# A change to a kernel

A Trainium2 kernel in raw Bass. Each change is traced through the code before it is run; then its result is given, and at the end why.

## The inputs

From the reference program:

~~~python
D_MODEL = 1024
BATCH = 1
SEQ = 256
DEPTH = 2
EPS = 1e-6
HEAD_DIM = 64
ROPE_THETA = 10000.0
BLOCK = 128
SWA_HEADS = 8
SWA_KV_HEADS = 2
SWA_WINDOW = BLOCK
DSA_HEADS = 8
DSA_KV_HEADS = 2
IDX_HEADS = 4
IDX_DIM = 64
DSA_TOPK = 256
RET_HEADS = 4
RET_KEY_DIM = 64
RET_VAL_DIM = 128
RET_CHUNK = 128
POOL_WINDOWS = (2, 4, 8, 16)
POOL_GROUP_DIM = 128
N_BRANCH = 4
BRANCH_WIDTH = 512
MEM_LEN = 256
X_HEADS = 4
X_HEAD_DIM = D_MODEL // X_HEADS
D_FF = (7 * D_MODEL) // 2
N_EXPERTS = 8
TOP_K = 2
IN_SIZES = (
    SWA_HEADS * HEAD_DIM, SWA_KV_HEADS * HEAD_DIM, SWA_KV_HEADS * HEAD_DIM,
    DSA_HEADS * HEAD_DIM, DSA_KV_HEADS * HEAD_DIM, DSA_KV_HEADS * HEAD_DIM,
    IDX_HEADS * IDX_DIM, IDX_DIM, IDX_HEADS,
    RET_HEADS * RET_KEY_DIM, RET_HEADS * RET_KEY_DIM, RET_HEADS * RET_VAL_DIM, RET_HEADS * RET_VAL_DIM,
    len(POOL_WINDOWS) * POOL_GROUP_DIM,
    N_BRANCH * D_MODEL,
)
D_IN = sum(IN_SIZES)
kernel_name = "hybrid_gated_parallel_mixer_block"
def setup_inputs(seed: int = 0) -> dict:
    key = jax.random.key(seed)
    ks = jax.random.split(key, 24)
    f32 = jnp.float32
    n_dense = (DEPTH + 1) // 2
    n_moe = DEPTH // 2
    n_pool = len(POOL_WINDOWS)
    xw = X_HEADS * X_HEAD_DIM
    def dense(k, shape, fan_in):
        return jax.random.normal(k, shape, f32) * (fan_in ** -0.5)
    def gain(k, shape, scale=0.02):
        return 1.0 + scale * jax.random.normal(k, shape, f32)
    return {
        "x": jax.random.normal(ks[0], (BATCH, SEQ, D_MODEL), f32),
        "mem": jax.random.normal(ks[1], (BATCH, MEM_LEN, D_MODEL), f32),
        "positions": jnp.arange(SEQ, dtype=jnp.int32)[None, :]
        + jax.random.randint(ks[2], (BATCH, 1), 0, 1024, dtype=jnp.int32),
        "norm_mix": gain(ks[3], (DEPTH, D_MODEL)),
        "w_in": dense(ks[4], (DEPTH, D_MODEL, D_IN), D_MODEL),
        "attn_sink": 0.5 * jax.random.normal(ks[5], (DEPTH, SWA_HEADS), f32),
        "w_branch": dense(ks[6], (DEPTH, N_BRANCH, BRANCH_WIDTH, D_MODEL), BRANCH_WIDTH),
        "w_out": dense(ks[7], (DEPTH, D_MODEL, D_MODEL), D_MODEL),
        "pool_w": dense(ks[8], (DEPTH, n_pool, POOL_GROUP_DIM, POOL_GROUP_DIM), POOL_GROUP_DIM),
        "pool_scale": gain(ks[9], (DEPTH, n_pool * POOL_GROUP_DIM), 0.1),
        "norm_cross": gain(ks[10], (DEPTH, D_MODEL)),
        "norm_mem": gain(ks[11], (DEPTH, D_MODEL)),
        "w_xq": dense(ks[12], (DEPTH, D_MODEL, xw), D_MODEL),
        "w_xkv": dense(ks[13], (DEPTH, D_MODEL, 2 * xw), D_MODEL),
        "w_xo": dense(ks[14], (DEPTH, xw, D_MODEL), xw),
        "norm_ffn": gain(ks[15], (DEPTH, D_MODEL)),
        "dense_w_gu": dense(ks[16], (n_dense, D_MODEL, 2 * D_FF), D_MODEL),
        "dense_w_down": dense(ks[17], (n_dense, D_FF, D_MODEL), D_FF),
        "router_w": dense(ks[18], (n_moe, D_MODEL, N_EXPERTS), D_MODEL),
        "moe_w_gu": dense(ks[19], (n_moe, N_EXPERTS, D_MODEL, 2 * D_FF), D_MODEL),
        "moe_w_down": dense(ks[20], (n_moe, N_EXPERTS, D_FF, D_MODEL), D_FF),
        "norm_final": gain(ks[21], (D_MODEL,)),
    }
def setup_inputs(seed=0):
    import zlib
    import numpy as np
    out = dict(_drawn_inputs(seed))
    spreads = {}
    factors = {'attn_sink': 4.372, 'norm_cross': 2.667, 'norm_final': 2.747}
    for name, (base, spread) in spreads.items():
        noise = np.random.default_rng([zlib.crc32(name.encode()), seed]).standard_normal(out[name].shape)
        drawn = base * np.exp(spread * noise) if base else spread * noise
        out[name] = __import__('jax').numpy.asarray(drawn.astype(out[name].dtype))
    for name, factor in factors.items():
        out[name] = (out[name] * factor).astype(out[name].dtype)
    return out
~~~

## The kernel

This version passes the check below. Parts that the changes do not touch are left out, as marked.

~~~python
import math
from contextlib import ExitStack
import numpy as np
import concourse.bass as bass
from concourse import mybir
F32 = mybir.dt.float32
F32R = mybir.dt.float32r
I32 = mybir.dt.int32
U32 = mybir.dt.uint32
ALU = mybir.AluOpType
ACT = mybir.ActivationFunctionType
AX = mybir.AxisListType
P = 128
# ... lines 14 to 31 left out
SPLIT_SLOTS = 3
UNIT = 512
# ... lines 34 to 42 left out
        for half in range(2):
# ... lines 44 to 54 left out
        self.sem, self.steps = sem, list(steps)
    def at(self, turn, step):
        return turn * len(self.steps) + (self.steps.index(step) + 1)
# ... lines 58 to 70 left out
def build(nc, x_in, mem_in, positions, norm_mix, w_in, attn_sink, w_branch, w_out, pool_w, pool_scale,
          norm_cross, norm_mem, w_xq, w_xkv, w_xo, norm_ffn, dense_w_gu, dense_w_down, router_w,
          moe_w_gu, moe_w_down, norm_final, out):
    DEPTH, D = norm_mix.shape
    T = x_in.shape[1]
    NT = T // P
    KD = D // P
    E, F = moe_w_down.shape[1], moe_w_down.shape[2]
    UNITS = F // UNIT
# ... lines 80 to 82 left out
    CH = {c.name: c for c in CHUNKS}
# ... lines 84 to 86 left out
    assert MIX_BLOCKS % CYCLE == 0 and FFN_BLOCKS % CYCLE == 0 and CYCLE == 2 * RAW_SLOTS == 2 * SPLIT_SLOTS
# ... lines 88 to 92 left out
    with ctx:
        def sb(name, shape, dt=F32):
            return ctx.enter_context(nc.sbuf_tensor(name, shape, dt))
        def sem(name):
            return ctx.enter_context(nc.semaphore(name))
# ... lines 98 to 103 left out
        w_hi = sb("w_hi", [P, SPLIT_SLOTS, 4, UNIT], F32R)
        w_lo = sb("w_lo", [P, SPLIT_SLOTS, 4, UNIT], F32R)
# ... lines 106 to 132 left out
        zeros = sb("zeros", [P, P], F32R)
# ... lines 134 to 136 left out
        pos_f = sb("pos_f", [P, NT])
# ... lines 138 to 180 left out
        y_sb = view(flat_heads, 2048, D)
        pick = view(flat_heads, 3072, NT, P)
        wpick = view(flat_heads, 3328, NT, P)
        wpick_t = view(flat_heads, 3584, NT, P)
# ... lines 185 to 203 left out
        bank = [ctx.enter_context(nc.psum_tensor(f"bank{i}", [P, 512], F32)) for i in range(8)]
        def acc(c, t):
            return bank[2 * c.parity + t]
        def small(name):
            return bank[4 + small_bank[name]]
# ... lines 209 to 217 left out
        block_used = sem("block_used")
# ... lines 219 to 232 left out
        ends_act = Signal(sem("ends_act"), ["sq", "root", "scaled"])
# ... lines 234 to 261 left out
        y_copied = Signal(sem("y_copied"), ["y"])
        pick_ready = Signal(sem("pick_ready"), ["pick", "weighted"])
        gather_full = Signal(sem("gather_full"), ["low", "high"])
        gather_hi = Signal(sem("gather_hi"), ["low", "high"])
        gather_lo = Signal(sem("gather_lo"), ["low", "high"])
        picks_full = Signal(sem("picks_full"), ["picks"])
        picks_copied = Signal(sem("picks_copied"), ["picks"])
        scatter_full = Signal(sem("scatter_full"), ["t0", "t1"])
        scatter_added = Signal(sem("scatter_added"), ["t0", "t1"])
        route_full = sem("route_full")
        route_dve = sem("route_dve")
        route_act = sem("route_act")
        routed = sem("routed")
        N_SMALL_LOADS = 10
        LAYER_6, MIX_6, FFN_6 = LAYER_BLOCKS // CYCLE, MIX_BLOCKS // CYCLE, FFN_BLOCKS // CYCLE
        def number(b):
            return b[0] * CYCLE + b[1]
        def slot(b):
            return b[1] % RAW_SLOTS
# ... lines 281 to 286 left out
        def plus(b, k):
            return (b[0], b[1] + k)
        def chunk_block(layer, c, i):
            return (layer * LAYER_6, c.first_block + i)
        def gu_block(base, u):
            return (base, 0) if isinstance(u, int) and u == 0 else (base + (u - 1), 4)
        def down_block(base, u):
            return (base, FFN_BLOCKS - 2) if isinstance(u, int) and u == UNITS - 1 else (base + (u + 1), 2)
        DENSE_BASE = MIX_6
        EXPERTS_BASE = LAYER_6 + MIX_6
        def job_base(j):
            return j * FFN_6 + EXPERTS_BASE
        def chunk_source(name, i, layer):
# ... lines 300 to 319 left out
            if name.startswith("gate"):
                branch, half = "ABCD".index(name[4]), int(name[5])
                return w1(w_in, 3908 + branch * 1024 + half * 512, 512)
            if name.startswith("up"):
                branch, half = "ABCD".index(name[2]), int(name[3])
                return w_branch[bass.ds(layer, 1), branch, :, half * 512:(half + 1) * 512].rearrange(
# ... lines 326 to 332 left out
        def down_source(w, e, unit, half):
            return w[bass.ds(e, 1), bass.ds(unit * UNIT, UNIT), half * 512:(half + 1) * 512].rearrange(
# ... lines 335 to 346 left out
        def used_at(b):
            return number(b) + (1 + SPLIT_SLOTS)
        def chunk_at(layer, name):
            return used_at((layer * LAYER_6, CH[name].last_block))
# ... lines 351 to 355 left out
        def _(sp):
# ... lines 357 to 368 left out
            start(sink_sb[:, :, :], attn_sink.rearrange("(a l) h -> a l h", a=1).broadcast_to([P, DEPTH, 8]))
            start(pw[:, :, :], pool_w[0].rearrange("g c d -> c g d"), pool_w_landed)
            def load_block(b, src, width=UNIT, alone=False):
                sp.wait_ge(lo_done, number(b) + 1)
# ... lines 373 to 375 left out
            def load_first_expert_block(b, src):
                if expert_slot(b) < RAW_SLOTS:
                    sp.wait_ge(lo_done, number(b) + 1)
# ... lines 379 to 381 left out
            def load_expert_block(b, src):
                sp.wait_ge(lo_done, number(b) + (1 + RAW_SLOTS - EXPERT_SLOTS))
                sp.dma_start(expert_raw[expert_slot(b)], src).then_inc(expert_landed[expert_slot(b)], 16)
            def load_gu(w, e, u, base, load):
                for j in range(4):
                    load(plus(gu_block(base, u), j), gu_source(w, e, u, j // 2, j % 2))
            def load_down(w, e, u, base, load):
                for j in range(2):
                    load(plus(down_block(base, u), j), down_source(w, e, u, j))
            def load_ffn(w_gu, w_down, e, base, load):
                load_gu(w_gu, e, 0, base, load)
                with sp.Fori(1, UNITS) as u:
                    load_gu(w_gu, e, u, base, load)
                    load_down(w_down, e, u - 1, base, load)
                load_down(w_down, e, UNITS - 1, base, load)
            with sp.Fori(0, DEPTH) as layer:
# ... lines 398 to 408 left out
                with sp.Else():
                    load_gu(moe_w_gu[0], 0, 0, job_base(0), load_first_expert_block)
                    for j in range(4):
                        b = plus(gu_block(job_base(0), 1), j)
                        (load_first_expert_block if j < 2 else load_expert_block)(b, gu_source(moe_w_gu[0], 0, 1, j // 2, j % 2))
                    load_down(moe_w_down[0], 0, 0, job_base(0), load_expert_block)
                    with sp.Fori(2, UNITS) as u:
                        load_gu(moe_w_gu[0], 0, u, job_base(0), load_expert_block)
                        load_down(moe_w_down[0], 0, u - 1, job_base(0), load_expert_block)
                    load_down(moe_w_down[0], 0, UNITS - 1, job_base(0), load_expert_block)
                    with sp.Fori(1, E) as e:
                        load_ffn(moe_w_gu[0], moe_w_down[0], e, job_base(e), load_expert_block)
# ... lines 421 to 423 left out
            with sp.If(n_more > 0):
                with sp.Fori(0, n_more) as k:
                    e = sp.value_load(route_i[0:1, bass.ds(k, 1)], min_val=0, max_val=E - 1)
                    load_ffn(moe_w_gu[0], moe_w_down[0], e, job_base(k + E), load_expert_block)
            sp.nop()
            sp.dma_start(final_gain, norm_final.rearrange("(a d) -> a d", a=1).broadcast_to([P, D])).then_inc(final_landed, 16)
# ... lines 430 to 434 left out
        def _(gp):
# ... lines 436 to 447 left out
            step(gp.memset(f32_of(zeros[:, :]), 0.0))
            step(gp.iota(work[:, :].bitcast(I32), pattern=[[1, T]], base=0, channel_multiplier=-1))
            settle()
            step(gp.affine_select(out=ident[:, :], in_=ident[:, :], compare_op=ALU.not_equal, fill=1.0, base=0,
                                  pattern=[[-1, P]], channel_multiplier=1))
            settle()
            gp.affine_select(out=triu[:, :], in_=ones[:, :], compare_op=ALU.is_gt, fill=0.0, base=0,
# ... lines 455 to 469 left out
            for g in range(4):
                for m, n in ((pool_m0, 144), (pool_m1, P)):
                    step(gp.affine_select(out=m[:, g, :], in_=m[:, g, :], compare_op=ALU.is_ge, fill=0.0,
                                          base=2 ** (g + 1) - 1, pattern=[[-1, n]], channel_multiplier=1))
# ... lines 474 to 494 left out
            def added(layer, name, t, out, a, b):
                gp.tensor_tensor(out, a, b, ALU.add).then_inc(rope_add.sem, 1)
# ... lines 497 to 514 left out
        def _(act):
            def hi(b, width=UNIT):
                act.wait_ge(raw_landed[slot(b)], landed_at(b))
                act.wait_ge(block_used, number(b) + 1)
                act.activation(w_hi[:, slot(b), :, 0:width], raw[:, slot(b), :, 0:width], ACT.Copy).then_inc(hi_done, 1)
            def expert_hi(b):
                act.wait_ge(expert_landed[expert_slot(b)], expert_landed_at(b))
                act.wait_ge(block_used, number(b) + 1)
                act.activation(w_hi[:, slot(b), :, :], expert_raw[expert_slot(b)], ACT.Copy).then_inc(hi_done, 1)
# ... lines 524 to 528 left out
            def norm(turn, sig, dve_sig, pre, src, dst):
# ... lines 530 to 534 left out
                act.activation(dst[:, 0, :], src[:, 0, :], ACT.Copy, scale=rs[:, 0:1]).then_inc(sig.sem, 1)
# ... lines 536 to 538 left out
            act.activation(rw_hi[:, :, :], rw[:, :, :], ACT.Copy).then_inc(setup_split, 1)
# ... lines 540 to 547 left out
            def split_scaled(layer, name, dst, pairs):
                act.wait_ge(small_full.sem, small_full.at(layer, name))
                for i, (k, col) in enumerate(pairs):
                    ins = act.activation(dst[:, 0, k, :], small(name)[:, i * T:(i + 1) * T], ACT.Copy, scale=gn[:, col:col + 1])
                ins.then_inc(act_hi.sem, 1)
            def split_rows(layer, name, dst, t):
                act.wait_ge(small_full.sem, small_full.at(layer, name))
                act.activation(dst[:, :, t * P:(t + 1) * P],
                                         small(name)[:, :].rearrange("p (k n) -> p k n", k=4), ACT.Copy).then_inc(act_hi.sem, 1)
            def split_pair(layer, name, dst, q):
                act.wait_ge(small_full.sem, small_full.at(layer, name))
                act.activation(dst[:, 0, 2 * q:2 * q + 2, :],
                                         small(name)[:, :].rearrange("p (k n) -> p k n", k=2), ACT.Copy).then_inc(act_hi.sem, 1)
            def copy_small(layer, name, dst, n):
                act.wait_ge(small_full.sem, small_full.at(layer, name))
                src = small(name)[:, 0:n * P].rearrange("p (k n) -> p k n", k=n)
                act.activation(dst, src, ACT.Copy).then_inc(bank_sem(name), 1)
            def evac_copy(layer, c, dst, func=ACT.Copy):
                act.wait_ge(block_used, chunk_at(layer, c.name))
# ... lines 567 to 594 left out
            def cross_exps(layer, t):
# ... lines 596 to 598 left out
                for i in range(2):
                    for j in range(2):
                        h = 2 * i + j
                        ins = act.activation(xs_scores[:, h, :], small(f"xs{t}{i}")[:, j * T:(j + 1) * T],
                                             ACT.Exp, bias=snm[:, h:h + 1], scale=0.0625, accum_out=ssum[:, h:h + 1])
                    ins.then_inc(bank_sem(f"xs{t}{i}"), 1)
# ... lines 605 to 607 left out
            def slot_work(layer, name):
                if name == "pu":
                    evac_copy(layer, CH[name], pu_rv)
                elif name == "idx":
                    for i in range(2):
                        act.wait_ge(small_full.sem, small_full.at(layer, f"pool{i}"))
                        (act.activation(pooled_t[:, 2 * i:2 * i + 2, :],
                                               small(f"pool{i}")[:, :].rearrange("p (g n) -> p g n", g=2), ACT.Copy)).then_inc(bank_sem(f"pool{i}"), 1)
# ... lines 616 to 679 left out
                elif name == "upB1":
                    for q in range(4):
                        split_pair(layer, f"m{q}", stat0, q)
                    for k in range(KD):
                        ins = act.activation(stat1[:, 0, k, :], memT[:, k, :], ACT.Copy, scale=gn[:, 16 + k:17 + k])
# ... lines 685 to 697 left out
                if name == "xkv2":
                    for q in range(4):
                        act.wait_ge(small_full.sem, small_full.at(layer, f"xq{q}"))
                        (act.activation(qT_x[:, 2 * q:2 * q + 2, :],
                                               small(f"xq{q}")[:, :].rearrange("p (k n) -> p k n", k=2), ACT.Copy)).then_inc(bank_sem(f"xq{q}"), 1)
# ... lines 703 to 708 left out
                    for q in range(4):
                        split_pair(layer, f"xt{q}", stat1, q)
                elif name == "xo1":
                    act.wait_ge(acc_free[1].sem, acc_free[1].at(layer, "xo1"))
# ... lines 713 to 719 stand in the diff
                def silu(u):
                    act.wait_ge(block_used, used_at(plus(gu_block(base, u), 1)))
                    if not (isinstance(u, int) and u == 0):
                        act.wait_ge(s_hid.sem, s_hid.at(first + (u - 1), "hid"))
                    for t in range(tiles):
                        ins = act.activation(silu_g[:, t, :], bank[t][:, :], ACT.Silu)
                    ins.then_inc(s_silu.sem, 1)
                def transposed(u):
                    act.wait_ge(s_tr.sem, s_tr.at(first + u, "tr"))
                    for t in range(tiles):
                        src = bank[(4 if kind == 0 else 2) + t][:, :].rearrange("p (k n) -> p k n", k=4)
                        ins = act.activation(stat1[:, 0, 0:4, t * P:(t + 1) * P], src, ACT.Copy)
                    ins.then_inc(s_hi.sem, 1)
                def body(u, last):
# ... lines 734 to 760 stand in the diff
                    for k in range(4):
                        col = 24 + 4 * i + k
# ... lines 763 to 768 stand in the diff
            with act.Fori(0, DEPTH) as layer:
                hi_chunk(layer, CHUNKS[0])
                act.wait_ge(layer_consts.sem, layer_consts.at(layer, "sinks"))
                act.wait_ge(setup_full, 5)
# ... lines 773 to 778 left out
                    slot_work(layer, c.name)
                with act.If(layer == 0):
                    feed_forward(DENSE_BASE, 0, 0)
                with act.Else():
# ... lines 783 to 799 stand in the diff
        def _(dve):
            def lo(b, width=UNIT):
                dve.wait_ge(hi_done, number(b) + 1)
                dve.tensor_tensor(w_lo[:, slot(b), :, 0:width], raw[:, slot(b), :, 0:width],
                                  f32_of(w_hi[:, slot(b), :, 0:width]), ALU.subtract).then_inc(lo_done, 1)
            def expert_lo(b):
                dve.wait_ge(hi_done, number(b) + 1)
# ... lines 807 to 827 left out
            link(dve.tensor_copy(pos_f[:, :], pos_i[:, :]))
            for t in range(NT):
                link(dve.tensor_scalar(ang[:, t, :], inv_freq, pos_f[:, t:t + 1], None, ALU.mult))
            link(dve.tensor_scalar(turns_i, ang, 1.0 / TWO_PI, None, ALU.mult))
            link(dve.tensor_copy(turns_f, turns_i))
            link(dve.scalar_tensor_tensor(out=red, in0=turns_f, scalar=-PI2_A, in1=ang, op0=ALU.mult, op1=ALU.add))
            link(dve.scalar_tensor_tensor(out=red, in0=turns_f, scalar=-PI2_B, in1=red, op0=ALU.mult, op1=ALU.add))
            link(dve.scalar_tensor_tensor(out=red, in0=turns_f, scalar=-PI2_C, in1=red, op0=ALU.mult, op1=ALU.add))
            def wrap(r):
                for op, edge, by in ((ALU.is_gt, math.pi, -TWO_PI), (ALU.is_lt, -math.pi, TWO_PI)):
                    link(dve.tensor_scalar(over, r, edge, by, op, ALU.mult))
                    link(dve.tensor_tensor(r, r, over, ALU.add))
                link(dve.tensor_scalar(r, r, 3.1415925, -3.1415925, ALU.min, ALU.max))
            link(dve.tensor_scalar(red2, red, math.pi / 2, None, ALU.add))
# ... lines 842 to 845 left out
            dve.tensor_copy(gains[:, :], bank[0][:, 0:72]).then_inc(setup_free, 1)
# ... lines 847 to 853 left out
            for q in range(4):
                dve.wait_ge(setup_full, q + 2)
                dve.tensor_copy(memT[:, 2 * q:2 * q + 2, :],
                                bank[4 + q][:, :].rearrange("p (k n) -> p k n", k=2)).then_inc(setup_free, 1)
# ... lines 858 to 879 left out
            def rotate(layer, name):
                c = CH[name]
                dve.wait_ge(block_used, chunk_at(layer, name))
                for t in range(NT):
# ... lines 884 to 888 left out
                    for dst_at, src_at, h in parts:
# ... lines 890 to 892 left out
                        dve.tensor_tensor(r2[:, :, 0, :], v[:, :, 1, :], nsin1[:, t:t + 1, :].broadcast_to([P, h, 32]),
                                          ALU.mult)
                        dve.tensor_tensor(r2[:, :, 1, :], v[:, :, 0, :], sin1[:, t:t + 1, :].broadcast_to([P, h, 32]),
                                          ALU.mult)
                        ins = dve.tensor_tensor(r1, src[:, src_at:src_at + h * 64].rearrange("p (h d) -> p h d", h=h),
                                                cos2[:, t:t + 1, :].broadcast_to([P, h, 64]), ALU.mult)
# ... lines 899 to 908 left out
            def select(layer, t):
# ... lines 910 to 914 left out
                for h in range(4):
                    if h == 0:
                        ins = dve.tensor_scalar(w, relu_sb[:, 0, 0:nk], iw[:, t, 0:1], None, ALU.mult)
                    else:
                        ins = dve.scalar_tensor_tensor(out=w, in0=relu_sb[:, h, 0:nk], scalar=iw[:, t, h:h + 1], in1=w,
                                                       op0=ALU.mult, op1=ALU.add)
                    ins.then_inc(weigh.sem, 1)
                    dve.wait_ge(weigh.sem, weigh.at(layer, f"{t} head{h}"))
                dve.tensor_tensor(w, w, causal, ALU.add).then_inc(rank.sem, 1)
# ... lines 924 to 937 left out
                dve.tensor_tensor(m, m, causal, ALU.add).then_inc(rank.sem, 1)
            def soft_start(layer, g):
# ... lines 940 to 952 left out
                for i in range(banks):
                    name = f"s_{g}_{i}"
                    dve.wait_ge(small_full.sem, small_full.at(layer, name))
                    (dve.tensor_tensor(scores[:, i * hn:(i + 1) * hn, 0:nk],
                                              small(name)[:, :].rearrange("p (h n) -> p h n", h=hn),
                                              mask.rearrange("p (a n) -> p a n", a=1).broadcast_to([P, hn, nk]),
                                              ALU.add)).then_inc(bank_sem(name), 1)
# ... lines 960 to 971 left out
            def soft_end(layer, g):
                sig = soft_dve[g]
                if g[0] == "a":
                    dve.wait_ge(soft_act[g].sem, soft_act[g].at(layer, "sink exp"))
                    dve.tensor_tensor(ssum[:, :], ssum[:, :], ses[:, :], ALU.add).then_inc(sig.sem, 1)
# ... lines 977 to 980 left out
            def soft_out(layer, g):
# ... lines 982 to 987 left out
                (dve.tensor_tensor(heads(dst, 8), heads(small(name)[:, :], 8),
                                          sinv[:, :].rearrange("p (h a) -> p h a", a=1).broadcast_to([P, 8, 64]),
                                          ALU.mult)).then_inc(bank_sem(name), 1)
            def gated(layer, name):
                branch, half, c = name[2], int(name[3]), CH[name]
                cols = slice(half * 512, (half + 1) * 512)
                dve.wait_ge(acc_free[CH[f"gate{branch}{half}"].parity].sem, acc_free[CH[f"gate{branch}{half}"].parity].at(layer, f"gate{branch}{half}"))
                dve.wait_ge(block_used, chunk_at(layer, name))
# ... lines 996 to 1000 left out
                if branch != "D":
                    dve.tensor_tensor(merged[:, :, cols], merged[:, :, cols], gate[:, :, :], ALU.add).then_inc(up_added.sem, 1)
            def residual(layer, name):
                c, half = CH[name], int(name[-1])
                dve.wait_ge(block_used, chunk_at(layer, name))
                for t in range(NT):
                    xs = x[:, t, half * 512:(half + 1) * 512]
                    ins = dve.tensor_tensor(xs, xs, acc(c, t)[:, :], ALU.add)
                ins.then_inc(acc_free[c.parity].sem, 1)
            def cross_start(layer, t):
                for i in range(2):
                    dve.wait_ge(small_full.sem, small_full.at(layer, f"xs{t}{i}"))
                    ins = dve.tensor_reduce(smx[:, 2 * i:2 * i + 2],
                                            small(f"xs{t}{i}")[:, :].rearrange("p (h n) -> p h n", h=2), AX.X, ALU.max)
# ... lines 1015 to 1017 left out
            def cross_inv(layer, t):
                dve.wait_ge(bank_sem(f"xs{t}1"), emptied_at(layer, f"xs{t}1"))
                dve.reciprocal(sinv[:, 4 * t:4 * t + 4], ssum[:, 0:4]).then_inc(xsoft_dve.sem, 1)
            def cross_out(layer, t):
                dve.wait_ge(xsoft_dve.sem, xsoft_dve.at(layer, f"inv{t}"))
                for i in range(2):
                    name = f"xo{t}{i}"
                    dve.wait_ge(small_full.sem, small_full.at(layer, name))
                    (dve.tensor_tensor(
                        tok[:, t, i * 512:(i + 1) * 512].rearrange("p (h n) -> p h n", h=2),
                        small(name)[:, :].rearrange("p (h n) -> p h n", h=2),
                        sinv[:, 4 * t + 2 * i:4 * t + 2 * i + 2].rearrange("p (h a) -> p h a", a=1).broadcast_to([P, 2, T]),
                        ALU.mult)).then_inc(bank_sem(name), 1)
            def slot_work(layer, name):
# ... lines 1032 to 1118 left out
                        split_pair(layer, f"xt{q}", stat1, q)
                elif name in ("xo0", "xo1"):
                    residual(layer, name)
                    if name == "xo1":
                        dve.wait_ge(acc_free[CH[name].parity].sem, acc_free[CH[name].parity].at(layer, name))
# ... lines 1124 to 1130 stand in the diff
                def hidden(u):
                    dve.wait_ge(s_silu.sem, s_silu.at(first + u, "silu"))
                    dve.wait_ge(block_used, used_at(plus(gu_block(base, u), 3)))
                    if not (isinstance(u, int) and u == 0):
                        dve.wait_ge(s_tr.sem, s_tr.at(first + (u - 1), "tr"))
                    for t in range(tiles):
                        ins = dve.tensor_tensor(hid[:, t, :], bank[tiles + t][:, :], silu_g[:, t, :], ALU.mult)
                    ins.then_inc(s_hid.sem, 1)
                def transposed(u):
                    dve.wait_ge(s_hi.sem, s_hi.at(first + u, "hi"))
                    for t in range(tiles):
                        cols = slice(t * P, (t + 1) * P)
                        src = bank[(4 if kind == 0 else 2) + t][:, :].rearrange("p (k n) -> p k n", k=4)
                        ins = dve.tensor_tensor(stat1[:, 1, 0:4, cols], src, f32_of(stat1[:, 0, 0:4, cols]), ALU.subtract)
                    ins.then_inc(s_lo.sem, 1)
                def add_half(u, half):
                    if kind:
                        return
                    dve.wait_ge(block_used, used_at(plus(down_block(base, u), half)))
                    for t in range(NT):
                        xs = x[:, t, half * 512:(half + 1) * 512]
                        ins = dve.tensor_tensor(xs, xs, bank[(6 if half == 0 else 4) + t][:, :], ALU.add)
                    ins.then_inc(ffn_acc.sem, 1)
                def body(u, last):
                    gu, dn = gu_block(base, u), down_block(base, u - 1)
# ... lines 1156 to 1163 stand in the diff
                    if not last:
                        low(gu_block(base, u + 1))
                    add_half(u - 1, 1)
# ... lines 1167 to 1183 stand in the diff
                ins.then_inc(pick_ready.sem, 1)
                for t in range(NT):
                    ins = dve.tensor_scalar(wpick[:, t, :], slots_iota[:, :], slot_of[:, t, bass.ds(j, 1)],
                                            gate_of[:, t, bass.ds(j, 1)], ALU.is_equal, ALU.mult)
                ins.then_inc(pick_ready.sem, 1)
            def gathered(j):
                for i, step in enumerate(("low", "high")):
                    dve.wait_ge(gather_hi.sem, gather_hi.at(j, step))
                    for k in range(4):
                        kt = 4 * i + k
                        ins = dve.scalar_tensor_tensor(out=stat0[:, 1, kt, 0:P], in0=bank[4 + i][:, k * P:(k + 1) * P],
                                                       scalar=gn[:, 24 + kt:25 + kt], in1=f32_of(stat0[:, 0, kt, 0:P]),
                                                       op0=ALU.mult, op1=ALU.subtract)
                    ins.then_inc(gather_lo.sem, 1)
            def route():
# ... lines 1199 to 1208 left out
                step(dve.tensor_copy(logits, bank[0][:, 0:16].rearrange("p (t e) -> p t e", t=NT)))
# ... lines 1210 to 1216 left out
                step(dve.tensor_scalar(w1c, rt_exp, 1.0, None, ALU.add))
                step(dve.reciprocal(w1c, w1c))
                step(dve.tensor_tensor(w2c, w1c, rt_exp, ALU.mult))
                for t in range(NT):
# ... lines 1221 to 1224 left out
                    step(dve.scalar_tensor_tensor(out=gates[:, t, :], in0=one2[:, t, :], scalar=w2c[:, t:t + 1],
                                                  in1=gates[:, t, :], op0=ALU.mult, op1=ALU.add))
                step(dve.tensor_tensor(member, one1, one2, ALU.add))
                assert made[0] == ROUTE_MEMBER, made
                dve.wait_ge(route_full, 2)
                step(dve.tensor_scalar(places, member, -NO_SLOT, NO_SLOT, ALU.mult, ALU.add))
                step(dve.tensor_tensor(places, places, bank[1][:, 0:16].rearrange("p (t e) -> p t e", t=NT), ALU.add))
# ... lines 1232 to 1235 left out
                step(dve.tensor_copy(count, bank[1][:, 16:24]))
                step(dve.tensor_scalar(over_e, count, float(P), None, ALU.is_gt))
                step(dve.tensor_copy(incl[:, 0:1], over_e[:, 0:1]))
                for e in range(1, 8):
                    step(dve.tensor_tensor(incl[:, e:e + 1], incl[:, e - 1:e], over_e[:, e:e + 1], ALU.add))
                step(dve.tensor_tensor(before, incl, over_e, ALU.subtract))
                for k in range(3):
# ... lines 1243 to 1246 left out
                    step(dve.tensor_scalar(none_k[:, k:k + 1], cnt_k[:, k:k + 1], -NO_SLOT, NO_SLOT, ALU.mult, ALU.add))
                    for t in range(NT):
                        step(dve.scalar_tensor_tensor(out=junk[:, t, :], in0=places[:, t, :], scalar=-float(P), in1=sel,
                                                      op0=ALU.add, op1=ALU.mult, accum_out=s_k[:, k, t:t + 1]))
                        step(dve.tensor_tensor(slot_of[:, t, E + k:E + k + 1], s_k[:, k, t:t + 1], none_k[:, k:k + 1], ALU.add))
# ... lines 1252 to 1256 left out
            with dve.Fori(0, DEPTH) as layer:
# ... lines 1258 to 1263 left out
                        lo_chunk(layer, after)
                    slot_work(layer, c.name)
                with dve.If(layer == 0):
                    feed_forward(DENSE_BASE, 0, 0)
                    take_layer_constants(1)
# ... lines 1269 to 1291 stand in the diff
            dve.wait_ge(final_landed, 16)
            for t, s in ((0, ends_act), (1, ends_dve)):
                dve.wait_ge(s.sem, s.at(1, "scaled"))
                dve.tensor_tensor(tok[:, t, :], tok[:, t, :], final_gain, ALU.mult).then_inc(final_rows, 1)
        @block.tensor
        def _(pe):
# ... lines 1298 to 1303 left out
            def consume(b, stationary, k0, dsts, n, first, last):
                pe.wait_ge(lo_done, number(b) + (1 + RAW_SLOTS))
                for t, dst in enumerate(dsts):
                    for kt in range(4):
                        ins = product(dst[:, 0:n], stationary, k0 + kt, slice(t * P, (t + 1) * P), b, kt, n,
                                      first and kt == 0, last and kt == 3)
                ins.then_inc(block_used, 1)
# ... lines 1311 to 1374 left out
            def cross_scores(layer, t):
                for i in range(2):
                    b = opened(layer, f"xs{t}{i}")
# ... lines 1378 to 1382 left out
            def cross_probs(layer, t):
                for i in range(2):
                    pe.wait_ge(bank_sem(f"xs{t}{i}"), emptied_at(layer, f"xs{t}{i}"))
# ... lines 1386 to 1536 left out
            def ready(layer, name):
                if name == "upD0":
                    pe.wait_ge(bank_sem("pooly1"), emptied_at(layer, "pooly1"))
                elif name == "upC0":
                    pe.wait_ge(bank_sem("tC1"), emptied_at(layer, "tC1"))
                elif name == "upA0":
# ... lines 1543 to 1549 stand in the diff
                    if not (isinstance(u, int) and u == 0):
                        pe.wait_ge((s_hid if which else s_silu).sem, (s_hid if which else s_silu).at(first + (u - 1), "hid" if which else "silu"))
                    gu = gu_block(base, u)
                    for i in range(2):
                        consume(plus(gu, 2 * which + i), stat0, 4 * i, [bank[tiles * which + t] for t in range(tiles)],
                                UNIT, i == 0, i == 1)
                def turn_hidden(u):
                    pe.wait_ge(s_hid.sem, s_hid.at(first + u, "hid"))
                    for t in range(tiles):
                        for k in range(4):
                            ins = pe.transpose(bank[(4 if kind == 0 else 2) + t][:, k * P:(k + 1) * P],
                                               hid[:, t, k * P:(k + 1) * P], ident[:, :])
                    ins.then_inc(s_tr.sem, 1)
                def down(u, guard):
                    pe.wait_ge(s_lo.sem, s_lo.at(first + u, "lo"))
                    dn = down_block(base, u)
                    for half in range(2):
                        if kind == 0:
                            if guard:
                                pe.wait_ge(ffn_acc.sem, ffn_acc.at(u - 1, f"half{half}"))
                            dsts = [bank[(6 if half == 0 else 4) + t] for t in range(NT)]
                            consume(plus(dn, half), stat1, 0, dsts, UNIT, True, True)
# ... lines 1572 to 1586 stand in the diff
                    up_half(u, 0)
                    if kind == 0:
                        pe.wait_ge(ffn_acc.sem, ffn_acc.at(u - 2, "half1"))
                    turn_hidden(u - 1)
                    up_half(u, 1)
                    down(u - 1, True)
# ... lines 1593 to 1599 stand in the diff
                    for k in range(4):
                        kt = 4 * i + k
                        for t in range(NT):
                            ins = pe.matmul(bank[4 + i][:, k * P:(k + 1) * P], tok[:, t, kt * P:(kt + 1) * P],
                                            pick[:, t, :], start=(t == 0), stop=(t == NT - 1))
                    ins.then_inc(gather_full.sem, 1)
            def turn_picks(j):
                pe.wait_ge(pick_ready.sem, pick_ready.at(j, "weighted"))
                for t in range(NT):
                    ins = pe.transpose(bank[3][:, t * P:(t + 1) * P], wpick[:, t, :], ident[:, :])
                ins.then_inc(picks_full.sem, 1)
            def scatter(j):
                pe.wait_ge(y_copied.sem, y_copied.at(j, "y"))
# ... lines 1613 to 1619 stand in the diff
            pe.wait_ge(inputs_landed, 16 * N_SMALL_LOADS)
            pe.wait_ge(consts_ready, 1)
            pe.transpose(bank[0][:, 0:72], gain_rows[0:72, :], ident[0:72, 0:72]).then_inc(setup_full, 1)
            pe.wait_ge(ends_act.sem, ends_act.at(0, "scaled"))
            pe.wait_ge(ends_dve.sem, ends_dve.at(0, "scaled"))
            for q in range(4):
                for i in range(4):
                    ins = pe.transpose(bank[4 + q][:, i * P:(i + 1) * P],
# ... lines 1628 to 1631 left out
            with pe.Fori(0, DEPTH) as layer:
# ... lines 1633 to 1641 left out
                with pe.If(layer == 0):
                    feed_forward(DENSE_BASE, 0, 0)
                with pe.Else():
                    for t in range(NT):
                        for k in range(KD):
                            tile = slice(t * P, (t + 1) * P)
                            dst = bank[0][:, 8 * t:8 * t + 8]
# ... lines 1649 to 1651 left out
                    ins.then_inc(route_full, 1)
                    pe.wait_ge(route_dve, ROUTE_MEMBER)
                    member = rt_area[:, 96:112].rearrange("p (t e) -> p t e", t=NT)
                    pe.matmul(bank[1][:, 0:8], triu[:, :], member[:, 0, :], start=True, stop=True)
                    pe.matmul(bank[1][:, 8:16], triu[:, :], member[:, 1, :], start=True, stop=False)
# ... lines 1657 to 1675 stand in the diff
        "moe_w_gu", "moe_w_down", "norm_final"]
def kernel(**inputs):
    import numpy as _np
    import concourse.bacc as _bacc
# ... lines 1680 to 1683 left out
    for name in _INS:
        a = _np.ascontiguousarray(inputs[name])
        arrays[f"in_{name}"] = a
        args.append(nc.dram_tensor(f"in_{name}", a.shape, _mybir.dt.from_np(a.dtype), kind="ExternalInput").ap())
    args.append(nc.dram_tensor("out_0", inputs["x"].shape, _mybir.dt.float32, kind="ExternalOutput").ap())
# ... lines 1689 to 1691 left out
~~~

## The check

Each version is built for the chip and then run in the instruction-level simulator with its race detector on. The run must end, and the outputs must be finite and agree with the reference within bounds. A version can fail by a data race, a semaphore race, a deadlock, NaN or inf, wrong values, a read of memory that it has not written, or a refusal by the build. The simulator fills memory that was never written with NaN and refuses most reads of bytes that still belong to an earlier tile.

## Change 1, to the kernel above

~~~diff
--- before.py
+++ after.py
@@ -713,7 +713,7 @@
                     norm(layer, norm_act, norm_dve, "ffn ", x, tok)
                     for q in range(4):
                         split_scaled(layer, f"f{q}", stat0, [(2 * q, 24 + 2 * q), (2 * q + 1, 25 + 2 * q)])
-            def feed_forward(base, first, kind):
+            def feed_forward(base, first, kind, job=None):
                 tiles = NT if kind == 0 else 1
                 s_tr, s_silu, s_hid, s_hi = ffn_tr[kind], ffn_silu[kind], ffn_hid[kind], ffn_hi[kind]
                 high = expert_hi if kind else hi
@@ -734,27 +734,32 @@
                     gu, dn = gu_block(base, u), down_block(base, u - 1)
                     high(plus(gu, 1))
                     high(plus(gu, 2))
+                    high(plus(gu, 3))
                     transposed(u - 1)
+                    high(dn)
                     silu(u)
-                    high(plus(gu, 3))
-                    high(dn)
                     high(plus(dn, 1))
                     if not last:
                         high(gu_block(base, u + 1))
                 gu = gu_block(base, 0)
-                for j in range(3):
+                high(gu)
+                if kind:
+                    rows_out(job)
+                for j in (1, 2):
                     high(plus(gu, j))
+                high(plus(gu, 3))
                 silu(0)
-                high(plus(gu, 3))
                 high(plus(gu, 4))
                 body(1, False)
+                if kind:
+                    picks(job)
                 with act.Fori(2, UNITS - 1) as u:
                     body(u, False)
                 body(UNITS - 1, True)
                 dn = down_block(base, UNITS - 1)
                 high(dn)
+                high(plus(dn, 1))
                 transposed(UNITS - 1)
-                high(plus(dn, 1))
             def gathered(j):
                 for i, step in enumerate(("low", "high")):
                     act.wait_ge(gather_full.sem, gather_full.at(j, step))
@@ -763,6 +768,11 @@
                         ins = act.activation(stat0[:, 0, 4 * i + k, 0:P], bank[4 + i][:, k * P:(k + 1) * P], ACT.Copy,
                                              scale=gn[:, col:col + 1])
                     ins.then_inc(gather_hi.sem, 1)
+            def rows_out(j):
+                act.wait_ge(block_used, number((job_base(j), 0)) + SPLIT_SLOTS)
+                for i in range(2):
+                    ins = act.activation(y_sb[:, i * 512:(i + 1) * 512], bank[6 + i][:, :], ACT.Copy)
+                ins.then_inc(y_copied.sem, 1)
             def picks(j):
                 act.wait_ge(picks_full.sem, picks_full.at(j, "picks"))
                 act.activation(wpick_t, bank[3][:, 0:T].rearrange("p (t n) -> p t n", t=NT), ACT.Copy).then_inc(picks_copied.sem, 1)
@@ -783,17 +793,12 @@
                     act.wait_ge(route_dve, ROUTE_DIFF)
                     act.activation(rt_exp, rt_diff, ACT.Exp).then_inc(route_act, 1)
                     gathered(0)
-                    picks(0)
                     act.wait_ge(routed, 1)
                     n_jobs = act.value_load(route_i[0:1, 3:4], min_val=0, max_val=3) + E
                     with act.Fori(0, n_jobs) as j:
-                        feed_forward(job_base(j), j * UNITS, 1)
-                        act.wait_ge(block_used, used_at(plus(down_block(job_base(j), UNITS - 1), 1)))
-                        for i in range(2):
-                            ins = act.activation(y_sb[:, i * 512:(i + 1) * 512], bank[6 + i][:, :], ACT.Copy)
-                        ins.then_inc(y_copied.sem, 1)
+                        feed_forward(job_base(j), j * UNITS, 1, j)
                         gathered(j + 1)
-                        picks(j + 1)
+                    rows_out(n_jobs)
                 act.nop()
             norm(1, ends_act, ends_dve, "", x, tok)
         @block.vector
@@ -1124,7 +1129,7 @@
                         norm(layer, norm_dve, norm_act, "ffn ", x, tok)
                         for q in range(4):
                             split_scaled(layer, f"f{q}", stat0, [(2 * q, 24 + 2 * q), (2 * q + 1, 25 + 2 * q)])
-            def feed_forward(base, first, kind):
+            def feed_forward(base, first, kind, job=None):
                 tiles = NT if kind == 0 else 1
                 s_tr, s_silu, s_hid, s_hi, s_lo = (s[kind] for s in (ffn_tr, ffn_silu, ffn_hid, ffn_hi, ffn_lo))
                 low = expert_lo if kind else lo
@@ -1156,8 +1161,8 @@
                     hidden(u - 1)
                     low(plus(gu, 1))
                     low(plus(gu, 2))
+                    low(plus(gu, 3))
                     transposed(u - 1)
-                    low(plus(gu, 3))
                     low(dn)
                     low(plus(dn, 1))
                     add_half(u - 1, 0)
@@ -1167,17 +1172,29 @@
                 gu = gu_block(base, 0)
                 for j in range(5):
                     low(plus(gu, j))
+                if kind:
+                    scattered(job)
                 body(1, False)
+                if kind:
+                    dve.wait_ge(picks_full.sem, picks_full.at(job, "picks"))
+                    pick_slots(job + 1)
                 with dve.Fori(2, UNITS - 1) as u:
                     body(u, False)
                 body(UNITS - 1, True)
                 dn = down_block(base, UNITS - 1)
                 hidden(UNITS - 1)
                 low(dn)
+                low(plus(dn, 1))
                 transposed(UNITS - 1)
-                low(plus(dn, 1))
                 add_half(UNITS - 1, 0)
                 add_half(UNITS - 1, 1)
+            def scattered(j):
+                for t in range(NT):
+                    dve.wait_ge(scatter_full.sem, scatter_full.at(j, f"t{t}"))
+                    for half in range(2):
+                        xs = x[:, t, half * 512:(half + 1) * 512]
+                        ins = dve.tensor_tensor(xs, xs, bank[(4 if t == 0 else 2) + half][:, :], ALU.add)
+                    ins.then_inc(scatter_added.sem, 1)
             def pick_slots(j):
                 for t in range(NT):
                     ins = dve.tensor_scalar(pick[:, t, :], slots_iota[:, :], slot_of[:, t, bass.ds(j, 1)], None, ALU.is_equal)
@@ -1269,23 +1286,16 @@
                     dve.wait_ge(ffn_acc.sem, ffn_acc.at(UNITS - 1, "half1"))
                 with dve.Else():
                     route()
+                    dve.memset(wpick_t, 0.0).then_inc(picks_copied.sem, 1)
                     pick_slots(0)
                     gathered(0)
                     dve.wait_ge(routed, 1)
                     n_jobs = dve.value_load(route_i[0:1, 3:4], min_val=0, max_val=3) + E
                     with dve.Fori(0, n_jobs) as j:
-                        feed_forward(job_base(j), j * UNITS, 1)
-                        dve.wait_ge(gather_full.sem, gather_full.at(j, "high"))
-                        dve.wait_ge(picks_full.sem, picks_full.at(j, "picks"))
-                        pick_slots(j + 1)
+                        feed_forward(job_base(j), j * UNITS, 1, j)
                         gathered(j + 1)
-                        for t in range(NT):
-                            dve.wait_ge(scatter_full.sem, scatter_full.at(j, f"t{t}"))
-                            for half in range(2):
-                                xs = x[:, t, half * 512:(half + 1) * 512]
-                                ins = dve.tensor_tensor(xs, xs, bank[2 * t + half][:, :], ALU.add)
-                            ins.then_inc(scatter_added.sem, 1)
-                    dve.wait_ge(scatter_added.sem, scatter_added.at(n_jobs - 1, "t1"))
+                    scattered(n_jobs)
+                    dve.wait_ge(scatter_added.sem, scatter_added.at(n_jobs, "t1"))
                     dve.memset(pos_f[:, :], 0.0)
                 dve.nop()
             norm(1, ends_dve, ends_act, "", x, tok)
@@ -1543,7 +1553,7 @@
                     pe.wait_ge(bank_sem("tA1"), emptied_at(layer, "tA1"))
                 elif name == "upB0":
                     pe.wait_ge(bank_sem("tB1"), emptied_at(layer, "tB1"))
-            def feed_forward(base, first, kind):
+            def feed_forward(base, first, kind, job=None):
                 tiles = NT if kind == 0 else 1
                 s_tr, s_silu, s_hid, s_lo = (s[kind] for s in (ffn_tr, ffn_silu, ffn_hid, ffn_lo))
                 def up_half(u, which):
@@ -1572,15 +1582,17 @@
                         else:
                             consume(plus(dn, half), stat1, 0, [bank[6 + half]], UNIT, False,
                                     isinstance(u, int) and u == UNITS - 1)
-                if kind:
-                    for half in range(2):
-                        pe.matmul(bank[6 + half][:, :], zeros[:, :],
-                                  zeros[:, :].rearrange("p (a n) -> p a n", a=1).broadcast_to([P, 4, P]),
-                                  start=True, stop=False)
                 up_half(0, 0)
                 up_half(0, 1)
+                if kind:
+                    scatter(job)
+                    open_sums()
                 up_half(1, 0)
+                if kind:
+                    pe.wait_ge(scatter_added.sem, scatter_added.at(job, "t1"))
                 turn_hidden(0)
+                if kind:
+                    turn_picks(job)
                 up_half(1, 1)
                 down(0, False)
                 with pe.Fori(2, UNITS) as u:
@@ -1593,7 +1605,14 @@
                 if kind == 0:
                     pe.wait_ge(ffn_acc.sem, ffn_acc.at(UNITS - 2, "half1"))
                 turn_hidden(UNITS - 1)
+                if kind:
+                    gather(job + 1)
                 down(UNITS - 1, True)
+            def open_sums(closed=False):
+                for half in range(2):
+                    pe.matmul(bank[6 + half][:, :], zeros[:, :],
+                              zeros[:, :].rearrange("p (a n) -> p a n", a=1).broadcast_to([P, 4, P]),
+                              start=True, stop=closed)
             def gather(j):
                 pe.wait_ge(pick_ready.sem, pick_ready.at(j, "pick"))
                 for i, step in enumerate(("low", "high")):
@@ -1613,7 +1632,7 @@
                 pe.wait_ge(picks_copied.sem, picks_copied.at(j, "picks"))
                 for t in range(NT):
                     for half in range(2):
-                        ins = pe.matmul(bank[2 * t + half][:, :], wpick_t[:, t, :], y_sb[:, half * 512:(half + 1) * 512],
+                        ins = pe.matmul(bank[(4 if t == 0 else 2) + half][:, :], wpick_t[:, t, :], y_sb[:, half * 512:(half + 1) * 512],
                                         start=True, stop=True)
                     ins.then_inc(scatter_full.sem, 1)
             pe.sem_inc(block_used, SPLIT_SLOTS)
@@ -1657,19 +1676,15 @@
                     pe.matmul(bank[1][:, 8:16], ones[:, :], member[:, 0, :], start=False, stop=True)
                     pe.matmul(bank[1][:, 16:24], ones[:, :], member[:, 0, :], start=True, stop=False)
                     pe.matmul(bank[1][:, 16:24], ones[:, :], member[:, 1, :], start=False, stop=True).then_inc(route_full, 1)
+                    open_sums(closed=True)
                     gather(0)
-                    turn_picks(0)
-                    pe.wait_ge(gather_lo.sem, gather_lo.at(0, "high"))
                     pe.wait_ge(routed, 1)
                     n_jobs = pe.value_load(route_i[0:1, 3:4], min_val=0, max_val=3) + E
                     with pe.Fori(0, n_jobs) as j:
-                        feed_forward(job_base(j), j * UNITS, 1)
-                        gather(j + 1)
-                        scatter(j)
-                        for t in range(NT):
-                            pe.wait_ge(scatter_added.sem, scatter_added.at(j, f"t{t}"))
-                        turn_picks(j + 1)
-                        pe.wait_ge(gather_lo.sem, gather_lo.at(j + 1, "high"))
+                        pe.wait_ge(gather_lo.sem, gather_lo.at(j, "high"))
+                        feed_forward(job_base(j), j * UNITS, 1, j)
+                    pe.wait_ge(gather_lo.sem, gather_lo.at(n_jobs, "high"))
+                    scatter(n_jobs)
                 pe.nop()
 _INS = ["x", "mem", "positions", "norm_mix", "w_in", "attn_sink", "w_branch", "w_out", "pool_w", "pool_scale",
         "norm_cross", "norm_mem", "w_xq", "w_xkv", "w_xo", "norm_ffn", "dense_w_gu", "dense_w_down", "router_w",
~~~

### Trace

1. Hunks, in order.
   - ACT `feed_forward`: gains `job`; `high(plus(gu, 3))` and `high(dn)` move earlier; `rows_out(job)` follows the first `high`, `picks(job)` follows `body(1, False)`; in the tail `high(plus(dn, 1))` precedes `transposed`.
   - ACT `rows_out`: waits on `block_used`, copies banks 6 and 7 to `y_sb`, increments `y_copied`.
   - ACT MoE branch: `picks(0)`, `picks(j + 1)` and the old copy leave; `rows_out(n_jobs)` stands after the loop.
   - DVE `feed_forward`: `low` order follows ACT; `scattered(job)` and `pick_slots(job + 1)` enter. `scattered` reads banks 4, 5, then 2, 3, and adds into `x`.
   - DVE branch: memset of `wpick_t` increments `picks_copied`; scatter adds leave the loop; `scattered(n_jobs)` and a new final wait.
   - PE: scatter of the earlier job, `open_sums`, `turn_picks` and `gather(job + 1)` enter `feed_forward`; scatter banks become 4, 5, 2, 3; `open_sums(closed=True)` runs before `gather(0)`; `scatter(n_jobs)` follows the loop.

2. Block order: can the new `high` order lock up? In a job, blocks 0 to 3 are `gu` of unit 0, 4 to 7 of unit 1, and 8, 9 `down` of unit 0. `high` of block b needs block b-3 consumed. Block 3 needs 0; `silu(0)` needs block 1; block 4 needs 1. In `body(1)` block 7 needs 4, which `up_half(1, 0)` consumes before `turn_hidden(0)`, so it comes before `transposed(0)` without a cycle. Block 8 needs 5, consumed in that same `up_half(1, 0)`; block 9 needs 6, consumed after `turn_hidden(0)`, which waits only on `hidden(0)`. A middle unit repeats this. In the tail, the second `down` block needs the unit's third `gu` block, consumed before the last `turn_hidden`. DVE has the matching order. No cycle appears, and dense has the same dependencies.

3. Counts of `picks_copied`: do the two incrementing engines meet the wrong wait? The memset makes it 1; `picks(0)` makes it 2. `scatter(0)` waits for 1. `picks(0)` waits for `picks_full.at(0)`, which PE raises in `turn_picks(0)`, behind `scatter(0)`. So 1 can only be the memset. `scatter(j)` waits j+1, which is `picks(j-1)`, the weights of job j-1; the last waits n+1 = `picks(n-1)`. The count is right, and only wide enough for the intended rows.

4. First trip data: what does `scatter(0)` read? `open_sums(closed=True)` writes zeros into banks 6 and 7 before `gather(0)`; ACT's `gathered(0)` has waited for `gather_full`, which PE raises later in its in-order matmul stream, so `rows_out(0)` reads written zeros. `wpick_t` is zero. The product is zero and x is unchanged. The memset itself is behind `route()`, where the other engines' mix work has come to the routing exchange.

5. Banks 6 and 7 across jobs: can `open_sums` overwrite sums still being copied? `scatter(job)` waits `y_copied.at(j, "y")` just before `open_sums()`. `rows_out(j)` waits `block_used` to `number((job_base(j), 0)) + SPLIT_SLOTS`; with the initial increment of 3 that is all blocks before job j. Both sides close.

6. Banks 2 to 5: scatter t1 uses 2 and 3, hidden transposes use 2, `turn_picks` uses 3, gather uses 4 and 5. PE waits `scatter_added.at(job, "t1")` before `turn_hidden(0)`, and DVE raises t0 before t1, so all four have been read. Before scatter, `wait_ge(gather_lo.sem, gather_lo.at(j, "high"))` covers 4 and 5, and `picks_copied` covers 3. Bank 2's last reader is the earlier job's `transposed`, covered by its last `down`.

7. `pick` and `wpick`: DVE rewrites them after `picks_full.at(job)`; PE's `gather(job)` lies before `turn_picks(job)`, and MATMULs complete in program order by the Trainium skill's TensorE page. Closed. `gather(1)` waits `pick_ready` 3, after 2 from `pick_slots(0)`.

8. The end of the branch: removed waits must be listed. Formerly ACT's last act was `picks(n_jobs)`, waiting `picks_full`; PE raised that in `turn_picks(j + 1)` behind `pe.wait_ge(scatter_added.sem, scatter_added.at(j, f"t{t}"))` for both t. Thus ACT, transitively, had all adds into `x` behind it before `norm(1, ends_act, ends_dve, "", x, tok)`.

9. Now ACT ends with `gathered(n_jobs)`, then `rows_out(n_jobs)`, `act.nop()`, and the norm of `x`. With n = 8: `rows_out(8)` waits only for the last `down` block, copies, and raises `y_copied` to 9. Only then can PE's `scatter(8)` start, then `scatter_full`, then DVE's `dve.tensor_tensor(xs, xs, ...)` into `x[:, 0, :]`. The final adds therefore lie after ACT's last printed wait, not before it.

10. Is ACT held elsewhere? DVE's `dve.wait_ge(scatter_added.sem, scatter_added.at(n_jobs, "t1"))` holds DVE only. The norm's copy reads `src[:, 0, :]`, that is `x[:, 0, :]`, and its "sq" step comes first in `ends_act`. Lines 530 to 534, the start of `norm`, are left out. At the ffn norm the printed code puts the wait for `x` outside, `acc_free[1].at(layer, "xo1")`, which fits a norm that does not wait for its source itself. At the final norm no printed wait stands between. A later wait on `ends_dve` for a statistic would not order the first read of `x`.

11. ACT thus squares `x[:, 0, :]` while PE's eight-job scatter has yet to land and DVE is to add to those bytes: a read and a write with nothing ordering them. If undetected it would also give a stale sum of squares, but the detector meets the overlap first.

12. Weighing: the pipelined steps, counts and banks close; the lost edge from `scatter_added` to ACT's final norm does not, on every schedule. Only an unseen wait at the head of `norm` would save it. The forecast is a data race on `x`.

Verdict before the run: it fails with a data race (chance of passing: 17 in 100).

### Result

The version failed with a data race.

~~~text
RaceCondition: Single-core race (core 0)
WRITE(x) without proper synchronization with prior op READ(x) which is Activation instruction #1110, but this WRITE is only synchronized with Activation instructions through #1109.
Prior Instruction I-2544 : ACT Activation out=[dt.float32@tok_set:[[2048, 128], [1, 1024]], dt.float32@ss_set:[[2, 128], [1, 1]]] in=[dt.float32@x_set:[[2048, 128], [1, 1024]], 0, 1, 0] func=ActivationFunctionType.Square  update:S[ends_act]++1
Current Instruction I-4260 : DVE TensorTensor wait:S[scatter_full]>=R[DVE_tmp_4257] out=[dt.float32@x_set:[[2048, 128], [1, 512]]] in=[dt.float32@x_set:[[2048, 128], [1, 512]], dt.float32@bank4_set:[[512, 128], [1, 512]]] op=AluOpType.add 
~~~

## Trying a fix

Step 9 found it: I-2544 is ACT's Square in the final norm, reading row block 0 of `x`; I-4260 is DVE's first add of `scattered(n_jobs)`, from bank4. ACT lost its edge from `scatter_added`, so a wait for the last adds must stand between `rows_out(n_jobs)` and that norm.

~~~diff
--- before.py
+++ after.py
@@ -800,4 +800,5 @@
                         gathered(j + 1)
                     rows_out(n_jobs)
+                    act.wait_ge(scatter_added.sem, scatter_added.at(n_jobs, "t1"))
                 act.nop()
             norm(1, ends_act, ends_dve, "", x, tok)
~~~

DVE makes 2 increments in each of n_jobs + 1 calls of `scattered`, so `at(n_jobs, "t1")`, 2 * n_jobs + 2, is reached exactly. The wait follows the `y_copied` increment that frees `scatter(n_jobs)`, and neither PE nor DVE needs ACT again before those adds, so no cycle forms. DVE's own norm is already held. The remaining risk is a second race in the final phase or a wrong value that the first fault hid. Chance of passing: 87 in 100.

The patched version passed the check.

The pass shows no race, deadlock or wrong value in the simulator on the paths run with these inputs; the patched version was not run on a chip. The wait cures the fault and undoes nothing of the pipelining. It is slightly wider than the printed read of `x[:, 0, :]` needs: `at(n_jobs, "t0")` would cover that, so the overlap with the second tile's adds is given up, as before the change. No other printed place needs it.

## Why change 1 failed

By the message, a write must be ordered after an earlier read of the same bytes. In the passing kernel that read came last, after all the adds, through `picks_full`, which PE raised behind both `scatter_added` waits.

A chip could give wrong values: the Trainium skill's overview says engines run in parallel and unsynchronised access is a real hazard. The first tile's sum of squares could miss the last job's contribution (not run).

The trace in hindsight. Steps 8 and 9 decided it, with 10 naming the missing edge.

Step 2 is false twice, harmlessly. "the second `down` block needs the unit's third `gu` block": in the tail, with 7 units, that block is 41 and needs 38, the first `down` block of unit 5; unit 6's third `gu` block is 36. "dense has the same dependencies": dense also waits on `ffn_acc` before `turn_hidden`.

Step 11 is false in "eight-job scatter": only the last job's rows remain.

Step 10 rested on left-out lines 530 to 534; the message settles that no wait there orders the Square against the add. The patched version's pass shows no deadlock or count error in the simulator.

To carry over. When a pipelining change moves a loop's last accumulation behind the loop, list every engine that next reads or writes the accumulated buffer, and check that some wait before that access still orders it after the last adds, directly or through another engine.
